# A change to a kernel

A Trainium2 kernel in raw Bass. Each change is traced through the code before it is run; then its result is given, and at the end why.

## The inputs

From the reference program:

~~~python
D_MODEL = 2048
BATCH = 1
SEQ = 512
DEPTH = 1
DEC_BATCH = 8
DEC_SEQ = 4
PAST_LEN = 2048
PAGE_SIZE = 128
N_HEADS = 8
HEAD_DIM = 128
ATTN_WIDTH = N_HEADS * HEAD_DIM
N_KV_HEADS = 2
GROUP = N_HEADS // N_KV_HEADS
KV_WIDTH = N_KV_HEADS * HEAD_DIM
IDX_HEADS = 16
IDX_DIM = 64
TOPK_MAX = 256
QBLOCK = 128
ROPE_THETA = 10000.0
CONV_WIDTH = D_MODEL - ATTN_WIDTH
CONV_KERNEL = 31
D_FF = -(-8 * D_MODEL // (3 * 256)) * 256
EPS = 1e-6
SPLIT_SIZES = (ATTN_WIDTH, KV_WIDTH, KV_WIDTH, IDX_HEADS * IDX_DIM, IDX_DIM, IDX_HEADS, 2 * CONV_WIDTH)
IN_WIDTH = sum(SPLIT_SIZES)
kernel_name = 'dsa_conformer_hybrid_step'
_gather_rows = jax.vmap(lambda rows, idx: rows[idx])
_drawn_inputs = setup_inputs
def setup_inputs(seed: int = 0) -> dict:
    key = jax.random.key(seed)
    ks = jax.random.split(key, 20)
    f32 = jnp.float32
    n_pages = PAST_LEN // PAGE_SIZE
    n_pool = (DEC_BATCH * n_pages * 5) // 4
    def nrm(k, shape, s):
        return jax.random.normal(k, shape, f32) * s
    page_table = jax.random.permutation(ks[6], n_pool)[:DEC_BATCH * n_pages].reshape(DEC_BATCH, n_pages).astype(jnp.int32)
    return {
        'x_prompt': nrm(ks[0], (BATCH, SEQ, D_MODEL), 1.0),
        'x_sample': nrm(ks[1], (DEC_BATCH, DEC_SEQ, D_MODEL), 1.0),
        'cache_k': nrm(ks[2], (DEPTH, n_pool, PAGE_SIZE, N_KV_HEADS, HEAD_DIM), 1.0),
        'cache_v': nrm(ks[3], (DEPTH, n_pool, PAGE_SIZE, N_KV_HEADS, HEAD_DIM), 1.0),
        'cache_idx_k': nrm(ks[4], (DEPTH, n_pool, PAGE_SIZE, IDX_DIM), 1.0),
        'state_conv': nrm(ks[5], (DEPTH, DEC_BATCH, CONV_KERNEL - 1, CONV_WIDTH), 0.5),
        'page_table': page_table,
        'norm_attn': 1.0 + nrm(ks[7], (DEPTH, D_MODEL), 0.05),
        'w_in': nrm(ks[8], (DEPTH, D_MODEL, IN_WIDTH), D_MODEL ** -0.5),
        'conv_dw': nrm(ks[9], (DEPTH, CONV_KERNEL, CONV_WIDTH), CONV_KERNEL ** -0.5),
        'conv_dw_bias': nrm(ks[10], (DEPTH, CONV_WIDTH), 0.02),
        'conv_ln_g': 1.0 + nrm(ks[11], (DEPTH, CONV_WIDTH), 0.05),
        'conv_ln_b': nrm(ks[12], (DEPTH, CONV_WIDTH), 0.02),
        'w_out': nrm(ks[13], (DEPTH, D_MODEL, D_MODEL), D_MODEL ** -0.5),
        'norm_ffn': 1.0 + nrm(ks[14], (DEPTH, D_MODEL), 0.05),
        'w_gate': nrm(ks[15], (DEPTH, D_MODEL, D_FF), D_MODEL ** -0.5),
        'w_up': nrm(ks[16], (DEPTH, D_MODEL, D_FF), D_MODEL ** -0.5),
        'w_down': nrm(ks[17], (DEPTH, D_FF, D_MODEL), D_FF ** -0.5),
        'norm_final': 1.0 + nrm(ks[18], (D_MODEL,), 0.05),
    }
def setup_inputs(seed=0):
    import zlib
    import numpy as np
    out = dict(_drawn_inputs(seed))
    spreads = {}
    factors = {'conv_dw_bias': 3.185, 'conv_ln_b': 6.484}
    for name, (base, spread) in spreads.items():
        noise = np.random.default_rng([zlib.crc32(name.encode()), seed]).standard_normal(out[name].shape)
        drawn = base * np.exp(spread * noise) if base else spread * noise
        out[name] = __import__('jax').numpy.asarray(drawn.astype(out[name].dtype))
    for name, factor in factors.items():
        out[name] = (out[name] * factor).astype(out[name].dtype)
    return out
~~~

## The kernel

This version passes the check below. Parts that the changes do not touch are left out, as marked.

~~~python
from contextlib import ExitStack, contextmanager
import numpy as np
import concourse.bass as bass
from concourse import mybir
F32 = mybir.dt.float32
F32R = mybir.dt.float32r
BF16 = mybir.dt.bfloat16
I32 = mybir.dt.int32
ALU = mybir.AluOpType
ACT = mybir.ActivationFunctionType
AX = mybir.AxisListType
P = 128
D = 2048
SEQ = 512
B, T = 8, 4
NS = B * T
NT = SEQ + NS
HALF = NT // 2
KT = D // P
NH, NKV, HD = 8, 2, 128
GRP = NH // NKV
IH, ID = 16, 64
PAST, PAGE = 2048, 128
NPG = PAST // PAGE
CW_, CK = 1024, 31
CT = CW_ // P
DFF = 5632
EPS = 1e-6
KP_, KS_ = min(256, SEQ // 4), min(256, (PAST + T) // 4)
INVALID, TAKEN, MASKED = -3.0e38, -3.3e38, -1.0e30
ISCALE = float(ID) ** -0.5 * float(IH) ** -0.5
ASCALE = float(HD) ** -0.5
# ... lines 33 to 39 stand in the diff
RING = 4
IB = 4
SLOTS, RSLOTS = 16, 12
SPP = 2
# ... lines 44 to 46 left out
P_QI = 0
P_U = P_QI + 4
P_Q = P_U + 8
P_K = P_Q + 4
P_V = P_K + 1
P_OUT = P_V + 1
P_FFN = P_OUT + KT // 2
P_CH = CJ + KT // 2
P_ALL = P_FFN + CH * P_CH
M_U, M_OUT, M_FFN, M_ALL = 2 * P_U + 1, 2 * P_OUT + 1, 2 * P_FFN + 1, 2 * P_ALL + 1
NCONST = 14
SEG = PAST // 4
SGW = SEG + NS
RB = 32
NB = SGW // RB
PAD = 16
NSK = PAST + NS
SW = [P * (i + 1) for i in range(4)]
SO = [0, 0, 256, 640]
BO = [0, 128, 384, 768]
# ... lines 67 to 70 left out
        self.fill = p + (2 + q) // RING + 1
        self.first = isinstance(p, int) and self.n < RING
class Chain:
    def __init__(self, eng, sem):
        self.eng, self.sem, self.n, self.reg = eng, sem, 0, 0
    def link(self, ins):
        ins.then_inc(self.sem, 1)
        self.n += 1
        self.eng.wait_ge(self.sem, self.n + self.reg)
# ... lines 80 to 87 left out
def build(nc, a, o):
    with ExitStack() as ctx:
        def sem(name):
            return ctx.enter_context(nc.semaphore(name))
        base = -(-nc.sbuf_base // 32) * 32
        ctx.enter_context(nc.sbuf_tensor("fence", [P, 53194], F32))
        def at(name, shape, dt, offset):
            return nc.alloc_sbuf_tensor_at(name, shape, dt, offset=base + offset)
# ... lines 96 to 101 left out
        ident = at("ident", [P, P], F32, C0)
# ... lines 103 to 107 left out
        S0 = C0 + 2816
# ... lines 109 to 112 left out
        biasP = at("biasP", [P, 1280], BF16, S0 + 31040)
# ... lines 114 to 118 left out
        kiT = at("kiT", [P, NT], F32, S0 + 47552)
        scP = at("scP", [P, 1152], F32, S0 + 49728)
        scS = at("scS", [P, SGW], F32, S0 + 54336)
# ... lines 122 to 129 left out
        R0 = S0 + 62656
# ... lines 131 to 135 left out
        rowselF = at("rowselF", [P, 2, P], F32, R0 + 24576)
        causF = at("causF", [P, P], F32, R0 + 25600)
# ... lines 138 to 140 left out
        vecA = at("vecA", [16, P], F32, S0 + 30208)
        cwN = at("cwN", [CK, CW_], F32, S0 + 26112)
        diag = at("diag", [P, 5, P], F32, S0 + 45376)
        idxN = at("idxN", [P, IB, NPG, ID], F32, R0)
# ... lines 145 to 150 stand in the diff
        hsel = at("hsel", [IH, P], F32, S0 + 30080)
        tsel = at("tsel", [P, NS], F32, S0 + 30592)
        tailm = at("tailm", [NS, NS], F32, S0 + 30720)
        rt = at("rt", [P, NT], F32, R0 + 23936)
        gbuf = at("gbuf", [P, SEQ + CK - 1 + B * (CK - 1 + T)], F32, R0)
        y = at("y", [P, CT, NT], F32, R0 + 3264)
        ga = at("ga", [P, NT], F32, R0 + 20672)
        sg = at("sg", [P, NT], F32, R0 + 22848)
        tg = at("tg", [P, P], F32, R0 + 26112)
        stN = at("stN", [120, 2, CW_], F32, S0)
        stT = at("stT", [P, CT, B * (CK - 1)], F32, S0 + 8192)
        cout = at("cout", [CK - 1 + NS, CW_], F32, S0 + 26880)
        tapS = at("tapS", [P, B, T, CK], F32, S0 + 17408)
        y2 = at("y2", [P, SEQ], F32, S0 + 21760)
        tap = at("tap", [P, 2, SEQ], F32, S0 + 49728)
        vT = at("vT", [P, NKV, NT], F32, S0 + 49728)
        kN = at("kN", [P, 5, 256], F32, S0 + 38848)
        mu = at("mu", [P, NT], F32, S0 + 21760)
        rl = at("rl", [P, NT], F32, S0 + 23936)
        sq = at("sq", [P, 2, NT], F32, S0 + 49728)
        pP = at("pP", [P, 3, SEQ], F32, S0 + 36672)
        pPT = at("pPT", [P, 2, 4, P], F32, S0 + 42816)
        ring_pages = at("ring_pages", [P, RSLOTS, 4, 256], F32, 0)
        own_pages = at("own_pages", [P, SLOTS - RSLOTS, 4, 256], F32, R0)
        late_pages = at("late_pages", [P, 4, 4, 256], F32, S0)
        kpT = [at("kpT0", [P, 2, NKV, 512], F32, R0 + 16384), at("kpT1", [P, 2, NKV, 512], F32, S0 + 54336)]
# ... lines 177 to 193 left out
        page = at("page", [P, B * NPG], I32, R0 + 27136)[64:65, :]
        m8 = at("m8", [P, 4, 8], F32, S0 + 36416)
        ps = ctx.enter_context(nc.psum_tensor("ps", [P, 8, 512], F32))
# ... lines 197 to 199 left out
        s_ev = sem("s_ev")
# ... lines 201 to 208 left out
        s_dve, s_pool = sem("s_dve"), sem("s_pool")
        s_wt, s_wtc = sem("s_wt"), sem("s_wtc")
        s_is, s_ir, s_ia = sem("s_is"), sem("s_ir"), sem("s_ia")
        s_caus = sem("s_caus")
        s_page = sem("s_page")
        s_ik = [sem(f"s_ik{i}") for i in range(IB)]
        s_iks = [sem(f"s_iks{i}") for i in range(IB)]
        s_it, s_ic = sem("s_it"), sem("s_ic")
        s_dt, s_dr, s_hs, s_xs = sem("s_dt"), sem("s_dr"), sem("s_hs"), sem("s_xs")
        s_st, s_stt, s_stc = sem("s_st"), sem("s_stt"), sem("s_stc")
        s_sg, s_conv, s_tg, s_tt, s_co = sem("s_sg"), sem("s_conv"), sem("s_tg"), sem("s_tt"), sem("s_co")
        s_tap, s_add = sem("s_tap"), sem("s_add")
        s_smul, s_ssum = sem("s_smul"), sem("s_ssum")
        s_topk = sem("s_topk")
        s_bias = sem("s_bias")
# ... lines 224 to 256 left out
        ic = a["cache_idx_k"][0]
        NPOOL = ic.shape[0]
        block = ctx.enter_context(nc.Block())
        def halves(ap):
            return ap.rearrange("p (h n) -> p h n", h=2)
# ... lines 262 to 270 left out
        def pv_bank(kv):
            rows = ps[:, (4, 7)[kv], 0:P].rearrange("p (b v g t) -> p b v g t", b=4, v=NKV, g=GRP)
            return rows[:, :, kv, :, :].rearrange("p b g t -> p g b t")
        def mixed(x, kv, g):
            c0 = SEQ + 4 * T * g
            return x[:, GRP * kv:GRP * kv + GRP, c0:c0 + 4 * T].rearrange("p g (b t) -> p g b t", b=4)
        def rows_out(eng, dst, src, last, width, sem_done):
            eng.copy(dst[:, 0:4, :], src.rearrange("p (i d) -> p i d", i=4))
            eng.copy(dst[0:NS, 4, :], last).then_inc(sem_done, 1)
# ... lines 280 to 292 stand in the diff
            s = n % SLOTS if n < 48 else n - 44
            return ring_pages[:, s, :, :] if s < RSLOTS else own_pages[:, s - RSLOTS, :, :]
        def turned_keys(q, kv):
# ... lines 296 to 298 left out
        def page_numbers(eng, g, k0, k1):
            at0 = [64 * g + NPG * (m % 4) + 4 * (m // 4) for m in range(16)]
            return [[eng.value_load(page[0:1, p + k:p + k + 1], min_val=0, max_val=NPOOL - 1) for k in range(k0, k1)]
                    for p in at0]
        def page_chunks(eng, k0, k1, landed, late):
            eng.wait_ge(s_page, 16)
            numbers = page_numbers(eng, 0, k0, k1)
            eng.wait_ge(s_mm, 2 * M_OUT)
            for n in list(range(48)) + list(range(60, 64)) + list(range(48, 60)):
                g, v = n // 32, n // 16 % 2
                if n == 32:
                    numbers = page_numbers(eng, 1, k0, k1)
                if n == RSLOTS:
                    eng.wait_ge(s_mix, CT)
                if SLOTS <= n < 48:
                    eng.wait_ge(s_chunk, 2 * (n - SLOTS + 1))
                elif 48 <= n < 60:
                    eng.wait_ge(s_chunk, 2 * (n - 12 + 1))
                for k in range(k0, k1):
                    eng.dma_start(page_slot(n)[:, k, :],
                                  (kc, vc)[v][bass.ds(numbers[n % 16][k - k0], 1), :, :].rearrange("a s d -> (a s) d")
                                  ).then_inc(landed[n % SLOTS] if n < 60 else late, 16)
        @block.sync
        def _(sp):
            def load(u, src, k=UK, cols=P):
                if not u.first:
                    sp.wait_ge(s_lo, u.n - RING + 1)
                sp.dma_start(raw[:, u.slot, 0:k, 0:cols], src).then_inc(s_raw[u.slot], 16)
            def col(w, c, hf):
                return w[:, UK * hf:UK * hf + UK, bass.ds(c, P)]
            sp.dma_start(ident[:, :], a["c_ident"]).then_inc(s_vec, 16)
            sp.dma_start(vecA[:, :], a["norm_attn"][0].rearrange("(k p) -> k p", p=P)).then_inc(s_vec, 16)
            for i in range(5):
                sp.dma_start(xN[i][0:tok[i], :], x_rows[i]).then_inc(s_xn[i], 16)
            sp.wait_ge(s_xn[3], 16)
# ... lines 334 to 338 left out
            with sp.Fori(1, 4) as i:
                for q in range(4):
                    load(Unit(P_QI + i, q), col(w_in, COL_QI + 256 * i + P * (q // 2), q % 2))
            def conv_input(i):
                for q in range(4):
# ... lines 344 to 351 stand in the diff
                for q in range(4):
                    load(Unit(P_Q + i, q), col(w_in, COL_Q + 256 * i + P * (q // 2), q % 2))
            for q in range(8):
                load(Unit(P_K, q), col(w_in, COL_K + P * (q // 2), q % 2))
            page_chunks(sp, 0, SPP, s_pg, s_late)
            def residual(i, s):
                sp.dma_start(xTr[:, s, :], xT_dram[:, bass.ds(2 * i + s, 1), :].rearrange("p a n -> p (a n)")
                             ).then_inc(s_xr[s], 16)
            sp.wait_ge(s_chunk, 2 * 36)
            for q in range(4):
                load(Unit(P_OUT, q), col(w_out, P * (q // 2), (1 - q, q % 2)[q // 2]))
            sp.wait_ge(s_sp[0], 32)
            sp.wait_ge(s_sp[1], 32)
            sp.wait_ge(s_gl, 4)
            for s in range(2):
                residual(0, s)
            with sp.Fori(1, 8) as i:
                for q in range(4):
                    load(Unit(P_OUT + i, q), col(w_out, 256 * i + P * (q // 2), q % 2))
                    if q % 2:
                        sp.wait_ge(s_ev, M_OUT + 2 * i + q // 2 - 1)
                        residual(i, q // 2)
            sp.dma_start(gfN[:, :], a["norm_final"].rearrange("(k p) -> k p", p=P)).then_inc(s_gf, 16)
# ... lines 375 to 385 left out
            for i in range(5):
                dst = o["y_prompt"][0][P * i:P * i + P, :] if i < 4 else o["y_sample"].rearrange("b t d -> (b t) d")
                for half, done, n in ((0, s_ya, 2 * i + 4), (1, s_yd, 2 * i + 2)):
                    sp.wait_ge(done, n)
                    sp.dma_start(dst[:, D // 2 * half:D // 2 * half + D // 2],
                                 yo[0:tok[i], i, D // 2 * half:D // 2 * half + D // 2]).then_inc(s_yo, 16)
            sp.wait_ge(s_yo, 160)
            sp.wait_ge(s_kio, 32)
            sp.wait_ge(s_cvo, 48)
            sp.wait_ge(s_ko, 32)
            sp.wait_ge(s_vo, 32)
        @block.gpsimd
        def _(pool):
# ... lines 399 to 403 left out
            pool.dma_start(page, a["page_table"].rearrange("(o b) n -> o (b n)", o=1)).then_inc(s_page, 16)
            nc.gpsimd.memset(ones[:, :], 1.0).then_inc(s_pool, 1)
            nc.gpsimd.memset(qpad[:, :, :, :], 0.0).then_inc(s_pool, 1)
            nc.gpsimd.memset(stat[:, :], EPS).then_inc(s_pool, 1)
# ... lines 408 to 413 left out
                pool.wait_ge(s_xe, 5 * (kb + 1))
                pool.dma_start(xT_dram[:, 4 * kb:4 * kb + 4, :], xT[:, kb % 2, :, :]).then_inc(s_sp[kb % 2], 16)
            pool.wait_ge(s_xl, 20)
# ... lines 417 to 433 stand in the diff
            pool.wait_ge(s_wtc, 2)
            pool.dma_start(stN[:, :, :], a["state_conv"][0].rearrange("(a b) s c -> (b s) a c", a=2)).then_inc(s_st, 16)
            pool.dma_start(o["conv_sample"][0][:, 0:CK - 1 - T, :], a["state_conv"][0][:, T:CK - 1, :]
# ... lines 437 to 441 left out
            def tap_sums(c, a0, a1):
                for k in range(max(a0, 1), a1):
                    n = (NA - 1) * c + k
                    pool.wait_ge(s_tap, NA * c + k + 1)
                    if k >= 2:
                        pool.wait_ge(s_add, n - 1)
                    nc.gpsimd.tensor_tensor(y2[:, :], y2[:, :], tap[:, (k - 1) % 2, :], ALU.add).then_inc(s_add, 1)
            def sampled_products(c):
                pool.wait_ge(s_tg, c + 1)
                if not (isinstance(c, int) and c == 0):
                    pool.wait_ge(s_ssum, 2 * c)
                for t in range(T):
                    nc.gpsimd.tensor_tensor(tapS[:, :, t, :], gs[:, :, t:t + CK], cw[:, bass.ds(c, 1), :].to_broadcast(
                        [P, B, CK]), ALU.mult).then_inc(s_smul, 1)
            pool.wait_ge(s_lo, 4 * P_U + 6)
            for q in range(4):
                low(Unit(P_U, 4 + q))
# ... lines 459 to 467 left out
            pool.wait_ge(s_co, CT)
# ... lines 469 to 471 left out
            def lows(p):
# ... lines 473 to 480 left out
            for c in range(CT):
                nc.gpsimd.tensor_tensor(y[:, c, :], y[:, c, :], rl[:, :], ALU.mult).then_inc(s_yn, 1)
# ... lines 483 to 492 left out
        def _(act):
# ... lines 494 to 504 left out
            act.wait_ge(s_pool, 3)
            act.wait_ge(s_ct, 1)
            nc.scalar.copy(vec[:, 0:16], ps[:, 0, 0:16]).then_inc(s_cc, 1)
# ... lines 508 to 534 left out
            nc.scalar.copy(vec[:, 16:56], ps[:, 4, 0:40]).then_inc(s_cc, 1)
            nc.scalar.copy(cw[:, :, :], ps[:, 5, 0:CT * CK].rearrange("p (c k) -> p c k", c=CT)).then_inc(s_cc, 1)
            for q in range(4, 6):
                hi(Unit(-1, 2 + q))
            def hi4(p):
                for q in range(4):
# ... lines 541 to 546 stand in the diff
                    act.wait_ge(s_is, n + 1)
                    if n >= 2:
                        act.wait_ge(s_ia, n - 1)
                    nc.scalar.activation(rel[:, n % 2, 0:SW[i]], ps[:, 4 + n % 4, 0:SW[i]], ACT.Relu).then_inc(s_ir, 1)
                    n += 1
            act.wait_ge(s_nt, 1)
            act.wait_ge(s_xl, 20)
# ... lines 554 to 576 stand in the diff
            def state_rows(c):
                act.wait_ge(s_tt, c + 1)
                nc.scalar.copy(cout[:, bass.ds(c * P, P)], ps[0:CK - 1 + NS, 6, 0:P]).then_inc(s_co, 1)
            def tap_products(c, a0, a1):
                for k in range(a0, a1):
                    if k >= 3:
                        act.wait_ge(s_add, (NA - 1) * c + k - 2)
                    if k == 0:
                        dst = y2[:, :]
                    else:
                        dst = tap[:, (k - 1) % 2, :]
                    nc.scalar.activation(dst, gbuf[:, ND + k:ND + k + SEQ], ACT.Copy,
                                         scale=cw[:, bass.ds(c, 1), ND + k]).then_inc(s_tap, 1)
            def conv_highs(i):
                act.wait_ge(s_tg, i)
                if not (isinstance(i, int) and i == 1):
                    act.wait_ge(s_conv, CN * (i - 1))
                for q in range(4):
                    tap_products(i - 1, NA * q // 4, NA * (q + 1) // 4)
                    hi(Unit(P_U + i, 4 + q))
            def conv_step(i):
                conv_highs(i)
                sigmoid_gate(M_U + 2 * i + 1)
# ... lines 600 to 625 left out
            act.wait_ge(s_ysl, CT)
            act.wait_ge(s_mm, 2 * M_OUT)
            for c in range(CT):
                nc.scalar.copy(xhi[:, 8 + c, :], y[:, c, :]).then_inc(s_yh, 1)
# ... lines 630 to 760 left out
        def _(dve):
            ve = nc.vector
            ch = Chain(dve, s_dve)
# ... lines 764 to 767 left out
            def x_low(n):
                kb, i = divmod(n, 5)
                dve.wait_ge(s_xh, n + 1)
                dst = (slice(None), slice(4 * kb, 4 * kb + 4), slice(P * i, P * i + tok[i]))
# ... lines 772 to 823 left out
            def rope(dst, slot, m, before, cos, sin, width):
# ... lines 825 to 827 left out
                for p0 in range(0, P, r):
                    q0 = p0 + r if p0 // r % 2 == 0 else p0 - r
                    ins = ve.tensor_tensor(rt2[p0:p0 + r], acc(slot, q0, q0 + r), sin[p0:p0 + r], ALU.mult)
                ins.then_inc(s_ev, 1)
                dve.wait_ge(s_ev, m + 1)
                ve.tensor_tensor(dst, dst, rt2, ALU.add).then_inc(s_proj, 1)
            def pair(p, first, second, mid=None, lows=True):
                if lows:
                    lo(Unit(p, 4))
                    lo(Unit(p, 5))
                dve.wait_ge(s_mm, 4 * p + 4)
                first()
                if mid:
                    mid()
                if lows:
                    lo(Unit(p, 6))
                    lo(Unit(p, 7))
                dve.wait_ge(s_mm, 4 * p + 6)
                second()
# ... lines 847 to 854 left out
            ve.tensor_scalar(wiP[:, :, :], ps[:, 7, 0:64].rearrange("p (i h) -> p i h", i=4), ISCALE, None, ALU.mult
                             ).then_inc(s_wtc, 1)
            dve.wait_ge(s_wtc, 1)
            n = 0
            for i in range(1, 4):
                for hh in range(IH):
                    dve.wait_ge(s_ir, n + 1)
                    dst = scP[:, SO[i]:SO[i] + SW[i]]
                    if hh == 0:
                        ve.tensor_scalar(dst, rel[:, n % 2, 0:SW[i]], wiP[:, i, 0:1], None, ALU.mult).then_inc(s_ia, 1)
                    else:
                        dve.wait_ge(s_ia, n)
                        ve.scalar_tensor_tensor(dst, rel[:, n % 2, 0:SW[i]], wiP[:, i, hh:hh + 1], dst,
# ... lines 868 to 879 stand in the diff
                r = slice(64 * par, 64 * par + 64)
                for b in range(B):
                    last = ve.scalar_tensor_tensor(wsel[r, b, par, T * b:T * b + T], ps[r, 7, T * b:T * b + T],
                                                   ISCALE, tsel[r, T * b:T * b + T], ALU.mult, ALU.mult)
            last.then_inc(s_wtc, 1)
# ... lines 885 to 892 stand in the diff
                for i in range(1, 4):
# ... lines 894 to 912 stand in the diff
            def taps(c, k0, k1):
                for k in range(k0, k1):
                    wk = cw[:, bass.ds(c, 1), k]
                    if k == 0:
                        ve.tensor_scalar(even_taps, gbuf[:, 0:SEQ], wk, vec[:, bass.ds(32 + c, 1)], ALU.mult, ALU.add
                                         ).then_inc(s_conv, 1)
                    elif k == 1:
                        ve.tensor_scalar(odd_taps, gbuf[:, 1:1 + SEQ], wk, None, ALU.mult).then_inc(s_conv, 1)
                    else:
                        dst = odd_taps if k % 2 else even_taps
                        dve.wait_ge(s_conv, CN * c + k - 1)
                        ve.scalar_tensor_tensor(dst, gbuf[:, k:k + SEQ], wk, dst, ALU.mult, ALU.add
                                                ).then_inc(s_conv, 1)
            def convolved(c):
                taps(c, ND // 2, ND)
                ys = y[:, bass.ds(c, 1), SEQ:NT].rearrange("p a n -> p (a n)")
                dve.wait_ge(s_smul, T * c + T)
                ve.reduce_sum(ys, tapS[:, :, :, :].rearrange("p b t k -> p (b t) k"), AX.X).then_inc(s_ssum, 1)
                dve.wait_ge(s_ssum, 2 * c + 1)
                ve.tensor_scalar(ys, ys, vec[:, bass.ds(32 + c, 1)], None, ALU.add).then_inc(s_ssum, 1)
                yp = y[:, bass.ds(c, 1), 0:SEQ].rearrange("p a n -> p (a n)")
                dve.wait_ge(s_conv, CN * c + ND)
                dve.wait_ge(s_add, (NA - 1) * c + NA - 1)
                ve.tensor_tensor(yp, odd_taps, y2[:, :], ALU.add).then_inc(s_conv, 1)
                dve.wait_ge(s_conv, CN * c + ND + 1)
                ve.tensor_tensor(yp, even_taps, yp, ALU.add).then_inc(s_conv, 1)
            def gated(c):
                if not (isinstance(c, int) and c == 0):
                    dve.wait_ge(s_conv, CN * c)
                ve.tensor_copy(gs[:, :, 0:CK - 1], stT[:, bass.ds(c, 1), :].rearrange("p a (b s) -> p (a b) s", b=B))
                dve.wait_ge(s_sg, c + 1)
                ve.tensor_tensor(gbuf[:, CK - 1:CK - 1 + SEQ], ga[:, 0:SEQ], sg[:, 0:SEQ], ALU.mult)
                ch.link(ve.tensor_tensor(gs[:, :, CK - 1:], ga[:, SEQ:].rearrange("p (b t) -> p b t", b=B),
                                         sg[:, SEQ:].rearrange("p (b t) -> p b t", b=B), ALU.mult))
                if not (isinstance(c, int) and c == 0):
                    dve.wait_ge(s_tt, c)
                ve.tensor_copy(tg[:, 0:CK - 1], gbuf[:, SEQ:SEQ + CK - 1])
                ve.tensor_copy(tg[:, CK - 1:CK - 1 + NS].rearrange("p (b t) -> p b t", b=B), gs[:, :, CK - 1:]).then_inc(s_tg, 1)
            def plain(dst, slot):
                ve.tensor_tensor(dst, acc(slot), rs2, ALU.mult).then_inc(s_ev, 1)
            def topk_sample(first, rounds):
                with dve.Fori(0, rounds) as r:
                    topk_round(first + r)
            def topk_round(r):
                ve.max(m8[:, 0, :], scS[:, :]).then_inc(s_topk, 1)
                dve.wait_ge(s_topk, T0 + 2 * r + 1)
                ve.tensor_copy(tops[:, bass.ds(8 * r, 8)], m8[:, 0, :])
                ve.match_replace(scS[:, :], m8[:, 0, :], scS[:, :], TAKEN).then_inc(s_topk, 1)
                topk_waits(T0 + 2 * r + 2)
            def pair_lists():
                for s in range(1, 4):
                    last = ve.tensor_copy(lists[:, s - 1, :], tops[NS * s:NS * s + NS, :])
# ... lines 965 to 975 left out
            def cut_value():
# ... lines 977 to 980 left out
                for s in range(1, 4):
                    last = ve.tensor_copy(vn[NS * s:NS * s + NS, 0:1], vn[0:NS, 0:1])
# ... lines 983 to 989 left out
            def running_counts(k):
                d = 1 << k
                src, dst = cum[k % 2], cum[1 - k % 2]
                ch.link(ve.tensor_tensor(dst[:, :, PAD:], src[:, :, PAD:], src[:, :, PAD - d:PAD + RB - d], ALU.add))
            def block_counts():
                ch.link(ve.tensor_copy(blk[:, 0, PAD:], cum[1][:, :, PAD + RB - 1]))
                for k in range(5):
                    d = 1 << k
                    src, dst = blk[:, k % 2, :], blk[:, 1 - k % 2, :]
                    ch.link(ve.tensor_tensor(dst[:, PAD:], src[:, PAD:], src[:, PAD - d:PAD + NB - d], ALU.add))
            def segment_needs():
                for s in range(3):
                    last = ve.tensor_copy(sel4[:, s:s + 1], blk[NS * s:NS * s + NS, 1, PAD + NB - 1:PAD + NB])
# ... lines 1003 to 1005 left out
                for s in range(4):
                    last = ve.tensor_copy(vn[NS * s:NS * s + NS, 1:2], need4[:, s:s + 1])
                ch.link(last)
            def chosen_bias():
                rank, mark = cum[1][:, :, PAD:], cum[0][:, :, PAD:]
                keys = scK[:, :].rearrange("p (b n) -> p b n", b=NB)
                ch.link(ve.tensor_tensor(rank, rank, blk[:, 1, PAD - 1:PAD - 1 + NB].unsqueeze(2).to_broadcast([P, NB, RB]),
                                         ALU.add))
                ch.link(ve.tensor_scalar(rank, rank, vn[:, 1:2], None, ALU.is_le))
                ch.link(ve.scalar_tensor_tensor(mark, keys, vn[:, 0:1], rank, ALU.is_equal, ALU.mult))
                ch.link(ve.scalar_tensor_tensor(rank, keys, vn[:, 0:1], mark, ALU.is_gt, ALU.max))
# ... lines 1017 to 1038 stand in the diff
            topk_sample(R1, 4)
            R1 += 4
            rope_pair(P_Q + 1, qT, 2, 11, c1, s1, HD, lows=False)
            topk_sample(R1, 2)
            R1 += 2
            dve.wait_ge(s_sums, 2)
            ve.tensor_scalar(halves(mu[:, :]), ps[:, 6:8, 0:HALF], 1.0 / CW_, None, ALU.mult).then_inc(s_mu, 1)
# ... lines 1046 to 1054 stand in the diff
                pair_lists()
                sort_lists(128)
            def first_counts():
                equal_marks()
# ... lines 1059 to 1063 left out
            rope_pair(P_Q + 3, qT, 6, 15, c1, s1, HD, mid=join_lists, lows=False)
# ... lines 1065 to 1076 left out
            for kv in range(NKV):
                last = ve.tensor_copy(
                    qpad[:, :, kv, 16 * kv:16 * kv + 16].rearrange("p b (g t) -> p g b t", g=GRP),
                    qT[:, GRP * kv:GRP * kv + GRP, SEQ:NT].rearrange("p g (b t) -> p g b t", b=B))
            last.then_inc(s_qp, 1)
            for x in range(32 + 4):
                if x < 32:
# ... lines 1084 to 1090 left out
                    ve.tensor_scalar(stat[:, 24 + x % 4:25 + x % 4], stat[:, 36 + x % 4:37 + x % 4], -ASCALE, None,
                                     ALU.mult).then_inc(s_nm, 1)
# ... lines 1093 to 1164 left out
            def ffn_dve(c, last):
# ... lines 1166 to 1179 left out
                def add(j, s):
# ... lines 1181 to 1212 left out
        def _(pe):
# ... lines 1214 to 1232 left out
            def pair(p):
                tile(p, 0)
                tile(p, 1)
            pe.wait_ge(s_vec, 16 * 2)
            te.transpose(ps[:, 0, 0:16], vecA[:, :], ident[0:16, 0:16]).then_inc(s_ct, 1)
# ... lines 1238 to 1251 left out
            for kb in range(4):
# ... lines 1253 to 1258 left out
                if kb == 2:
                    pe.wait_ge(s_pool, 1)
# ... lines 1261 to 1267 left out
                    te.transpose(ps[:, 4, 0:40], vecN[:, :], ident[0:40, 0:40])
                    for c in range(CT):
                        ins = te.transpose(ps[:, 5, CK * c:CK * c + CK], cwN[:, P * c:P * c + P], ident[0:CK, 0:CK])
                    ins.then_inc(s_ct, 1)
            tile(P_QI, 1)
            with pe.Fori(1, 4) as i:
                pair(P_QI + i)
            pe.wait_ge(s_proj, 1)
# ... lines 1276 to 1281 stand in the diff
            for i in range(1, 4):
                for hh in range(IH):
                    if n >= 4:
                        pe.wait_ge(s_ir, n - 3)
                    p0 = 64 * (hh % 2)
                    te.matmul(ps[:, 4 + n % 4, 0:SW[i]], qT[p0:p0 + 64, hh // 2, P * i:P * i + P],
                              kiT[p0:p0 + 64, 0:SW[i]], start=True, stop=True).then_inc(s_is, 1)
                    n += 1
            pe.wait_ge(s_ir, 3 * IH)
            for i in range(4):
                te.transpose(ps[:, 4, ID * i:ID * i + ID], kiT[0:64, P * i:P * i + P], ident[0:64, 0:64])
# ... lines 1293 to 1344 stand in the diff
            def new_state(c):
                pe.wait_ge(s_tg, c + 1)
                if not (isinstance(c, int) and c == 0):
                    pe.wait_ge(s_co, c)
                te.transpose(ps[:, 6, 0:P], tg[:, :], ident[:, :]).then_inc(s_tt, 1)
            pair(P_U)
            with pe.Fori(1, CT) as i:
                tile(P_U + i, 0)
# ... lines 1353 to 1358 left out
            pe.wait_ge(s_conv, CN * CT)
            pe.wait_ge(s_ssum, 2 * CT)
            pe.wait_ge(s_co, CT)
# ... lines 1362 to 1367 left out
            for c in range(CT):
# ... lines 1369 to 1372 left out
                ins.then_inc(s_sqm, 1) if c < CT - 1 else ins.then_inc(s_sums, 1)
# ... lines 1374 to 1438 left out
            for g in range(2):
# ... lines 1440 to 1442 left out
                for c in range(5):
                    w = SEG if c < 4 else NS
                    r0, c0 = NS * min(c, 3), SEG * (c // 4)
# ... lines 1446 to 1474 left out
                for c in range(4):
# ... lines 1476 to 1485 left out
                    for k in range(4):
                        for b in range(4):
                            ins = te.matmul(ps[32 * b:32 * b + 32, 7, 0:256], pST[:, 4 * c + k, 32 * b:32 * b + 32],
                                            page_slot(n0 + b)[:, k, :], start=(c == 0 and k == 0), stop=False,
                                            skip_group_check=True)
# ... lines 1491 to 1568 left out
def constants():
# ... lines 1570 to 1572 left out
    for n, width in ((0, HD), (2, ID)):
        half = width // 2
# ... lines 1575 to 1606 left out
~~~

## The check

Each version is built for the chip and then run in the instruction-level simulator with its race detector on. The run must end, and the outputs must be finite and agree with the reference within bounds. A version can fail by a data race, a semaphore race, a deadlock, NaN or inf, wrong values, a read of memory that it has not written, or a refusal by the build. The simulator fills memory that was never written with NaN and refuses most reads of bytes that still belong to an earlier tile.

## Change 1, to the kernel above

~~~diff
--- before.py
+++ after.py
@@ -33,7 +33,7 @@
 COL_Q, COL_K, COL_V, COL_QI, COL_KI = 0, 1024, 1280, 1536, 2560
 COL_U = COL_KI + ID + IH
 KIW = ID + IH
-EARLY = 12
+FIRST = 11
 NA = 10
 ND = CK - NA
 CN = ND + 2
@@ -145,6 +145,8 @@
         idxT = at("idxT", [P, 2, NPG // 2, P], F32, R0 + 16384)
         kiN = at("kiN", [P, 5, ID], F32, R0 + 24576)
         rel = at("rel", [P, 2, 512], F32, S0 + 17408)
+        relI = [rel, at("rel1", [P, 2, 512], F32, S0 + 54336)]
+        relT = at("relT", [64, B, NS], F32, R0 + 25856)
         wT = at("wT", [IH, NT], F32, S0 + 21760)
         qiS = at("qiS", [P, B, 2, IH, T], F32, S0 + 23936)
         wsel = at("wsel", [P, B, 2, NS], F32, S0 + 28032)
@@ -280,13 +282,21 @@
         def store_rows(eng, prompt, sample, src, sem_done):
             eng.dma_start(prompt.rearrange("(i p) d -> p i d", p=P), src[:, 0:4, :]).then_inc(sem_done, 16)
             eng.dma_start(sample, src[0:NS, 4, :]).then_inc(sem_done, 16)
-        def index_pages(eng, b, g0, g1, landed):
-            if b >= IB:
-                eng.wait_ge(s_it, 2 * (b - IB + 1))
-            with eng.Fori(g0, g1) as g:
+        def index_pages(eng, b, landed):
+            with eng.Fori(0, NPG) as g:
                 pg = eng.value_load(page[0:1, bass.ds(b * NPG + g, 1)], min_val=0, max_val=NPOOL - 1)
                 eng.dma_start(idxN[:, b % IB, bass.ds(g, 1), :].rearrange("p a d -> p (a d)"),
                               ic[bass.ds(pg, 1), :, :].rearrange("a s d -> (a s) d")).then_inc(landed[b % IB], 16)
+        def index_numbers(eng, g0):
+            return [[eng.value_load(page[0:1, b * NPG + g:b * NPG + g + 1], min_val=0, max_val=NPOOL - 1)
+                     for g in range(g0, g0 + NPG // 2)] for b in range(IB, B)]
+        def late_index_pages(eng, numbers, g0, landed):
+            for b in range(IB, B):
+                eng.wait_ge(s_it, 2 * (b - IB + 1))
+                for g in range(NPG // 2):
+                    eng.dma_start(idxN[:, b % IB, g0 + g, :],
+                                  ic[bass.ds(numbers[b - IB][g], 1), :, :].rearrange("a s d -> (a s) d")
+                                  ).then_inc(landed[b % IB], 16)
         def page_slot(n):
             if n >= 60:
                 return late_pages[:, n - 60, :, :]
@@ -344,8 +354,8 @@
                     load(Unit(P_U + i, q), col(w_in, COL_U + P * i + CW_ * (q // 2), q % 2))
             conv_input(0)
             sp.wait_ge(s_page, 16)
-            for b in range(IB, B):
-                index_pages(sp, b, NPG // 2, NPG, s_iks)
+            numbers = index_numbers(sp, NPG // 2)
+            late_index_pages(sp, numbers, NPG // 2, s_iks)
             with sp.Fori(1, 8) as i:
                 conv_input(i)
             with sp.Fori(0, 4) as i:
@@ -417,17 +427,20 @@
             pool.wait_ge(s_ssq, 5)
             pool.wait_ge(s_caus, 1)
             pool.wait_ge(s_ct, 2)
+            nc.gpsimd.memset(wsel[:, :, :, :], 0.0).then_inc(s_pool, 1)
+            nc.gpsimd.memset(qiS[:, :, :, :, :], 0.0).then_inc(s_pool, 1)
             for dst, name in ((hsel, "c_hsel"), (tsel, "c_tsel"), (tailm, "c_tail")):
                 pool.dma_start(dst[:, :], a[name]).then_inc(s_const, 16)
             pool.wait_ge(s_page, 16)
-            for b in range(B):
-                index_pages(pool, b, 0, NPG if b < IB else NPG // 2, s_ik)
-                if b == IB - 1:
-                    pool.wait_ge(s_ia, 3 * IH)
-                    for i in range(1, 4):
-                        v = scP[:, SO[i] + SW[i] - P:SO[i] + SW[i]]
-                        nc.gpsimd.affine_select(out=v, in_=v, compare_op=ALU.is_ge, fill=INVALID, base=0,
-                                                pattern=[[-1, P]], channel_multiplier=1).then_inc(s_pool, 1)
+            for b in range(IB):
+                index_pages(pool, b, s_ik)
+            numbers = index_numbers(pool, 0)
+            pool.wait_ge(s_ia, 3 * IH)
+            for i in range(1, 4):
+                v = scP[:, SO[i] + SW[i] - P:SO[i] + SW[i]]
+                nc.gpsimd.affine_select(out=v, in_=v, compare_op=ALU.is_ge, fill=INVALID, base=0,
+                                        pattern=[[-1, P]], channel_multiplier=1).then_inc(s_pool, 1)
+            late_index_pages(pool, numbers, 0, s_ik)
             pool.wait_ge(s_nc, 1)
             store_rows(pool, o["idx_k_prompt"][0, 0], o["idx_k_sample"][0].rearrange("b t d -> (b t) d"), kiN, s_kio)
             pool.wait_ge(s_is, 3 * IH)
@@ -541,6 +554,19 @@
                     hi(Unit(p, 4 + q))
             with act.Fori(0, 4) as i:
                 hi4(P_QI + i)
+            def keys_turned(b, g):
+                act.wait_ge(s_it, 2 * b + g + 1)
+                if b >= 2:
+                    act.wait_ge(s_dt, 2 * (b - 1) + 1)
+                nc.scalar.copy(idxT[:, b % 2, 4 * g:4 * g + 4, :], ps[:, g, :].rearrange("p (k n) -> p k n", k=4)
+                               ).then_inc(s_ic, 1)
+            def relu_scores(b, c):
+                act.wait_ge(s_dt, 2 * b + c + 2)
+                if b >= 2:
+                    act.wait_ge(s_hs, 2 * (b - 1) + 1)
+                nc.scalar.activation(relI[b % 2][:, c, :], ps[:, (2, 6)[b % 2] + c, :], ACT.Relu).then_inc(s_dr, 1)
+            for g in range(2):
+                keys_turned(0, g)
             n = 0
             for i in range(1, 4):
                 for hh in range(IH):
@@ -554,23 +580,17 @@
             act.wait_ge(s_proj, 9)
             rows_out(nc.scalar, kiN, ps[:, 4, 0:4 * ID], ps[0:NS, 5, 0:ID], ID, s_nc)
             act.wait_ge(s_ia, 3 * IH)
+            act.wait_ge(s_dt, 1)
+            nc.scalar.activation(relT[:, :, :], ps[0:64, 6, 0:B * NS].rearrange("p (b n) -> p b n", b=B), ACT.Relu
+                                 ).then_inc(s_dr, 1)
             for b in range(B):
-                for g in range(2):
-                    act.wait_ge(s_it, 2 * b + g + 1)
-                    if b >= 2:
-                        act.wait_ge(s_dt, 3 * (b - 1))
-                    nc.scalar.copy(idxT[:, b % 2, 4 * g:4 * g + 4, :], ps[:, 5, :].rearrange("p (k n) -> p k n", k=4)
-                                   ).then_inc(s_ic, 1)
-                for c in range(3):
-                    n = 3 * b + c
-                    r, w = (P, 512) if c < 2 else (P // 2, NS)
-                    act.wait_ge(s_dt, n + 1)
-                    if n >= 2:
-                        act.wait_ge(s_hs, n - 1)
-                    nc.scalar.activation(rel[0:r, n % 2, 0:w], ps[0:r, 6 + n % 2, 0:w], ACT.Relu).then_inc(s_dr, 1)
+                for c in range(2):
+                    if b < B - 1:
+                        keys_turned(b + 1, c)
+                    relu_scores(b, c)
             for c in range(CT):
                 act.wait_ge(s_stt, c + 1)
-                nc.scalar.copy(stT[:, c, :], ps[:, 4 + c % 4, 0:240]).then_inc(s_stc, 1)
+                nc.scalar.copy(stT[:, c, :], ps[:, (6, 7, 0, 1)[c % 4], 0:240]).then_inc(s_stc, 1)
             def sigmoid_gate(m):
                 act.wait_ge(s_ev, m + 1)
                 nc.scalar.activation(sg[:, :], sg[:, :], ACT.Sigmoid).then_inc(s_sg, 1)
@@ -868,12 +888,12 @@
                                                 ALU.mult, ALU.add).then_inc(s_ia, 1)
                     n += 1
             dve.wait_ge(s_proj, 9)
-            ve.memset(wsel[:, :, :, :], 0.0)
-            ch.link(ve.memset(qiS[:, :, :, :, :], 0.0))
+            dve.wait_ge(s_pool, 5)
             for half in range(2):
                 for src in range(2):
-                    ve.tensor_copy(qiS[64 * half:64 * half + 64, :, half, src::2, :].rearrange("p b j t -> p j b t"),
+                    last = ve.tensor_copy(qiS[64 * half:64 * half + 64, :, half, src::2, :].rearrange("p b j t -> p j b t"),
                                    qT[64 * src:64 * src + 64, :, SEQ:NT].rearrange("p j (b t) -> p j b t", t=T))
+            last.then_inc(s_wtc, 1)
             dve.wait_ge(s_wt, 2)
             dve.wait_ge(s_const, 16 * NCONST)
             for par in range(2):
@@ -885,8 +905,7 @@
             def topk_waits(count):
                 dve.wait_ge(s_topk, count)
                 ve.tensor_copy(stat[:, 61:62], stat[:, 60:61])
-            dve.wait_ge(s_pool, 6)
-            with dve.Fori(0, KP_ // 8) as r:
+            def prompt_round(r):
                 for i in range(1, 4):
                     ve.max(m8[:, i, :], scP[:, SO[i]:SO[i] + SW[i]]).then_inc(s_topk, 1)
                 topk_waits(6 * r + 3)
@@ -894,19 +913,23 @@
                     v = scP[:, SO[i]:SO[i] + SW[i]]
                     ve.match_replace(v, m8[:, i, :], v, TAKEN).then_inc(s_topk, 1)
                 topk_waits(6 * r + 6)
-            for i in range(1, 4):
-                last = ve.tensor_scalar(biasP[:, BO[i]:BO[i] + SW[i]], scP[:, SO[i]:SO[i] + SW[i]],
-                                        0.5 * (INVALID + TAKEN), MASKED, ALU.is_gt, ALU.mult)
-            last.then_inc(s_bias, 1)
-            dve.wait_ge(s_hs, 3 * B)
+            def prompt_bias():
+                for i in range(1, 4):
+                    last = ve.tensor_scalar(biasP[:, BO[i]:BO[i] + SW[i]], scP[:, SO[i]:SO[i] + SW[i]],
+                                            0.5 * (INVALID + TAKEN), MASKED, ALU.is_gt, ALU.mult)
+                last.then_inc(s_bias, 1)
+            dve.wait_ge(s_pool, 8)
+            with dve.Fori(0, FIRST) as r:
+                prompt_round(r)
+            dve.wait_ge(s_hs, 2 * B + 1)
             ve.memset(scS[0:3 * NS, SEG:SGW], INVALID)
             for s in range(4):
                 rows = scS[NS * s:NS * s + NS, 0:SEG].rearrange("p (k r n) -> p k r n", r=2, n=P)
                 for par in range(2):
-                    ve.tensor_copy(rows[:, :, par, :],
-                                   ps[NS * par:NS * par + NS, s // 2, 256 * (s % 2):256 * (s % 2) + 256].rearrange(
-                                       "p (k n) -> p k n", k=2))
-            ch.link(ve.tensor_tensor(scS[3 * NS:P, SEG:SGW], ps[0:NS, 4, 0:NS], tailm[:, :], ALU.add))
+                    r0 = 2 * NS * (s // 2) + NS * par
+                    ve.tensor_copy(rows[:, :, par, :], ps[r0:r0 + NS, 4, 256 * (s % 2):256 * (s % 2) + 256].rearrange(
+                        "p (k n) -> p k n", k=2))
+            ch.link(ve.tensor_tensor(scS[3 * NS:P, SEG:SGW], ps[0:NS, 5, 0:NS], tailm[:, :], ALU.add))
             ch.link(ve.tensor_copy(scK[:, :], scS[:, :]))
             ve.memset(gbuf[:, 0:CK - 1], 0.0).then_inc(s_xs, 1)
             even_taps, odd_taps = ps[:, 4, 0:SEQ], ps[:, 5, 0:SEQ]
@@ -1017,22 +1040,28 @@
                 dve.wait_ge(s_cvo, 48)
                 ve.tensor_scalar(biasS[:, :].rearrange("p (b n) -> p b n", b=NB), rank, 0.5, MASKED, ALU.is_lt, ALU.mult
                                  ).then_inc(s_bias, 1)
-            def u_step(c, conv):
+            T0 = 6 * (KP_ // 8)
+            def u_step(c):
                 pair(P_U + c, lambda: plain(halves(ga[:, :]), 0), lambda: plain(halves(sg[:, :]), 1),
-                     mid=(lambda: taps(c - 1, 0, ND // 2)) if conv else None, lows=False)
-                if conv:
-                    convolved(c - 1)
+                     mid=lambda: taps(c - 1, 0, ND // 2), lows=False)
+                convolved(c - 1)
                 gated(c)
-                topk_round(EARLY + c)
-            T0 = 6 * (KP_ // 8)
-            topk_sample(0, EARLY)
+                for k in range(2):
+                    topk_round(2 * c - 2 + k)
+            def prompt_rounds(r0, r1):
+                for r in range(r0, r1):
+                    prompt_round(r)
             dve.wait_ge(s_stc, CT)
             dve.wait_ge(s_kio, 32)
             ch.link(ve.memset(tg[:, :], 0.0))
-            u_step(0, False)
+            pair(P_U, lambda: plain(halves(ga[:, :]), 0), lambda: plain(halves(sg[:, :]), 1),
+                 mid=lambda: prompt_rounds(FIRST, FIRST + 2), lows=False)
+            gated(0)
+            prompt_rounds(FIRST + 2, KP_ // 8)
+            prompt_bias()
             with ch.loop(1, CT, 1) as c:
-                u_step(c, True)
-            R1 = EARLY + CT
+                u_step(c)
+            R1 = 2 * CT - 2
             dve.wait_ge(s_tg, CT)
             rope_pair(P_Q, qT, 0, 9, c1, s1, HD, mid=lambda: taps(CT - 1, 0, ND // 2), lows=False)
             convolved(CT - 1)
@@ -1046,9 +1075,7 @@
             topk_sample(R1, 2)
             R1 += 2
             rope_pair(P_Q + 2, qT, 4, 13, c1, s1, HD, lows=False)
-            topk_sample(R1, 4)
-            R1 += 4
-            assert R1 == KS_ // 8
+            topk_sample(R1, KS_ // 8 - R1)
             dve.wait_ge(s_sqrt, 2)
             ve.reciprocal(rl[:, :], rl[:, :]).then_inc(s_rl, 1)
             def join_lists():
@@ -1276,6 +1303,21 @@
             for i in range(4):
                 ins = te.transpose(ps[:, 7, IH * i:IH * i + IH], wT[:, P * i:P * i + P], ident[0:IH, 0:IH])
             ins.then_inc(s_wt, 1)
+            def turn(b, g):
+                if g == 0:
+                    pe.wait_ge(s_ik[b % IB], 16 * (NPG if b < IB else NPG + NPG // 2))
+                    if b >= IB:
+                        pe.wait_ge(s_iks[b % IB], 16 * (NPG // 2))
+                if b:
+                    pe.wait_ge(s_ic, 2 * (b - 1) + g + 1)
+                for k in range(4):
+                    q = 8 * g + 2 * k
+                    ins = te.transpose(ps[:, g, P * k:P * k + P],
+                                       idxN[:, b % IB, q:q + 2, :].rearrange("p a d -> p (a d)"), ident[:, :])
+                ins.then_inc(s_it, 1)
+            pe.wait_ge(s_ev, M_U - 1)
+            for g in range(2):
+                turn(0, g)
             pe.wait_ge(s_proj, 9)
             pe.wait_ge(s_wtc, 1)
             n = 0
@@ -1293,52 +1335,46 @@
             te.transpose(ps[0:NS, 5, 0:ID], kiT[0:64, SEQ:NT], ident[0:64, 0:64]).then_inc(s_nt, 1)
             pe.wait_ge(s_const, 16 * NCONST)
             te.matmul(ps[:, 7, 0:NS], hsel[:, :], wT[:, SEQ:NT], start=True, stop=True).then_inc(s_wt, 1)
+            def scores(b, c):
+                pe.wait_ge(s_ic, 2 * b + c + 1)
+                if b:
+                    pe.wait_ge(s_dr, (2 * (b - 2) + c + 2) if b >= 2 else 1)
+                te.matmul(ps[:, (2, 6)[b % 2] + c, :], qiS[:, b, :, :, :].rearrange("p r h t -> p (r h t)"),
+                          idxT[:, b % 2, 4 * c:4 * c + 4, :].rearrange("p k n -> p (k n)"),
+                          start=True, stop=True).then_inc(s_dt, 1)
+            def head_sums(b):
+                pe.wait_ge(s_dr, 2 * b + 3)
+                for c in range(2):
+                    te.matmul(ps[64 * c:64 * c + 64, 4, :], wsel[:, b, :, :].rearrange("p r n -> p (r n)"),
+                              relI[b % 2][:, c, :], start=(b == 0), stop=(b == B - 1), skip_group_check=True
+                              ).then_inc(s_hs, 1)
             pe.wait_ge(s_nc, 1)
             pe.wait_ge(s_ev, M_U)
             pe.wait_ge(s_wtc, 2)
-            def head_sum(n):
-                b, c = divmod(n, 3)
-                pe.wait_ge(s_dr, n + 1)
-                if c < 2:
-                    te.matmul(ps[0:2 * NS, c, :], wsel[:, b, :, :].rearrange("p r n -> p (r n)"), rel[:, n % 2, :],
-                              start=(b == 0), stop=(b == B - 1)).then_inc(s_hs, 1)
+            for b in range(B):
+                ins = te.matmul(ps[0:64, 6, NS * b:NS * b + NS], qiS[0:64, b, 0, :, :].rearrange("p h t -> p (h t)"),
+                                kiT[0:64, SEQ:NT], start=True, stop=True)
+            ins.then_inc(s_dt, 1)
+            for b in range(B):
+                for c in range(2):
+                    if b < B - 1:
+                        turn(b + 1, c)
+                    scores(b, c)
+                if b == 0:
+                    pe.wait_ge(s_wtc, 3)
+                    for t in range(B):
+                        ins = te.matmul(ps[0:NS, 5, 0:NS], wsel[0:64, t, 0, :], relT[:, t, :], start=(t == 0),
+                                        stop=(t == B - 1))
+                    ins.then_inc(s_hs, 1)
                 else:
-                    te.matmul(ps[0:NS, 4, 0:NS], wsel[0:64, b, 0, :], rel[0:64, n % 2, 0:NS],
-                              start=(b == 0), stop=(b == B - 1)).then_inc(s_hs, 1)
-            for b in range(B):
-                pe.wait_ge(s_ik[b % IB], 16 * (NPG if b < IB else NPG + NPG // 2))
-                if b >= IB:
-                    pe.wait_ge(s_iks[b % IB], 16 * (NPG // 2))
-                for g in range(2):
-                    if b or g:
-                        pe.wait_ge(s_ic, 2 * b + g)
-                    for k in range(4):
-                        q = 8 * g + 2 * k
-                        ins = te.transpose(ps[:, 5, P * k:P * k + P],
-                                           idxN[:, b % IB, q:q + 2, :].rearrange("p a d -> p (a d)"), ident[:, :])
-                    ins.then_inc(s_it, 1)
-                pe.wait_ge(s_ic, 2 * b + 2)
-                for c in range(3):
-                    n = 3 * b + c
-                    if n >= 2:
-                        pe.wait_ge(s_dr, n - 1)
-                    if c < 2:
-                        te.matmul(ps[:, 6 + n % 2, :], qiS[:, b, :, :, :].rearrange("p r h t -> p (r h t)"),
-                                  idxT[:, b % 2, 4 * c:4 * c + 4, :].rearrange("p k n -> p (k n)"),
-                                  start=True, stop=True).then_inc(s_dt, 1)
-                    else:
-                        te.matmul(ps[0:64, 6 + n % 2, 0:NS], qiS[0:64, b, 0, :, :].rearrange("p h t -> p (h t)"),
-                                  kiT[0:64, SEQ:NT], start=True, stop=True).then_inc(s_dt, 1)
-                    if n >= 1:
-                        head_sum(n - 1)
-            head_sum(3 * B - 1)
+                    head_sums(b - 1)
+            head_sums(B - 1)
             pe.wait_ge(s_st, 16)
-            pe.wait_ge(s_xs, 1)
             for c in range(CT):
                 if c >= 4:
                     pe.wait_ge(s_stc, c - 3)
                 for half in range(2):
-                    ins = te.transpose(ps[:, 4 + c % 4, 120 * half:120 * half + 120], stN[:, half, P * c:P * c + P],
+                    ins = te.transpose(ps[:, (6, 7, 0, 1)[c % 4], 120 * half:120 * half + 120], stN[:, half, P * c:P * c + P],
                                        ident[0:120, 0:120])
                 ins.then_inc(s_stt, 1)
             pe.wait_ge(s_stc, CT)
~~~

### Trace

1. Hunks in order.
   - `EARLY` goes and `FIRST = 11` appears.
   - `relI` (second half at S0+54336) and `relT` (R0+25856) are added.
   - Index page loads are split into `index_pages`, `index_numbers` and `late_index_pages` (`idxN`, `s_ik`, `s_iks`, `s_it`).
   - SP and Pool call them. Pool also zeroes `wsel` and `qiS`, adding two to `s_pool`.
   - ACT gets `keys_turned` (banks 0, 1) and `relu_scores` (banks 2, 3, 6, 7), and `stT` copies from banks 6, 7, 0, 1.
   - DVE waits `s_pool` 5 and 8, adds a `s_wtc` increment, splits the prompt top-k into `prompt_round` and `prompt_bias`, and reads scores from banks 4 and 5.
   - The u phase now interleaves `prompt_rounds` and `prompt_bias` around `gated(0)`, and runs two sample rounds per step.
   - PE gets `turn`, `scores` and `head_sums`, and loses its wait on `s_xs`.

2. Space of the new tiles. `relI[1]` takes 2*512*4 = 4096 bytes, S0+54336 to S0+58432. It covers `scS` (544*4 = 2176 bytes). `scS` is first filled after `dve.wait_ge(s_hs, 2 * B + 1)`, which is 17. The increments are one for the tail plus 2 for each of 8 batches, 17 in all, and the last follows the last read of `relI[1]`. What else lies between 56512 and 58432 is in left-out lines.

3. `relT` takes 8*32*4 = 1024 bytes, R0+25856 to R0+26880. `kiN` ends at 24576+1280 = 25856, so they only touch. `rt` ends at R0+26112 and overlaps, but ACT has passed `act.wait_ge(s_proj, 9)` before writing `relT`. `tg` starts at R0+26112, and DVE zeroes it after `s_hs` 17, past the tail matmul's read. `page` starts at 27136.

4. Could the early `keys_turned(0, g)` hit `rt`, still used by the rope? It writes `idxT[:, 0]`, R0+16384 to R0+20480, and `rt` starts at R0+23936. `idxT[:, 1]` does reach `rt`, but is first written after `s_proj` 9. No clash.

5. Banks 0 and 1 at `turn(0, g)`. `M_U - 1` is 8, so eight of nine evacuations are counted. The ninth is a second tile, read from slot 1, while the turn uses banks 0 and 1. The definition of `acc` is left out; `scores` on banks 2 and 3 wait for `M_U`, consistent with slot 1 there.

6. The turn and score loop. For b=0, c=0: `turn(1, 0)` waits `s_ic` 1, then `scores(0, 0)` waits `s_ic` 1. ACT has produced 1 and 2 before the prompt scores. For b=4, c=0: `scores` waits `s_dr` 2*2+0+2 = 6, which is the tail relu plus five, that is batch 2's chunk 0. This is the last reader of bank 2. For b=7, c=1: `s_ic` 16 is the total of 8*2. `head_sums(7)` waits `s_dr` 17, the total of 1+16. On ACT, `keys_turned(2, 0)` waits `s_dt` 3, the tail plus both chunks of batch 0, so `idxT[:, 0]` is free. `relu_scores(2, c)` waits `s_hs` 3, the tail plus both sums of batch 0. The counts agree.

7. Head sums write 64 rows of bank 4 at partitions 0 and 64. By the Trainium skill's PSUM page a first matmul clears written bits only in the quadrants it writes, so the two groups in one bank do not disturb each other. The DVE read row, `2 * NS * (s // 2) + NS * par`, picks chunk s//2 and parity, matching the output rows.

8. Does dropping `pe.wait_ge(s_xs, 1)` free a bank too early? DVE reads banks 4 and 5 for `scS`; the state transposes now use 6, 7, 0, 1. Their last readers are covered by `s_dr` 17 and `s_ic` 16, both already passed. PE then waits `s_stc` CT before tiles of `P_U`. It closes.

9. Zeroing on Pool. `wsel` and `qiS` cover S0+23936 to S0+30080, overlapping `cwN`, whose transposes end at `s_ct` 2, awaited just before. `s_pool` is 3, then 5, then 8 after the three selects. DVE waits 5 before filling and 8 before the rounds. PE waits `s_wtc` 2 for `qiS` and 3 for `wsel`. Those agree.

10. Late pages. SP and Pool each hold 4*8 = 32 numbers, the size of the 16*2 lists in `page_numbers`. Batch 4 waits `s_it` 2, which PE produces before the prompt scores without needing those pages. No cycle there.

11. The deferred rounds. `prompt_round(11)` and `(12)` run in `mid` of `pair(P_U)`. Then come `gated(0)`, `prompt_rounds(13, 16)` and `prompt_bias()`. Semaphore `s_topk` stands at 6*16 = 96 at the end, equal to `T0`. Sample rounds number 14 in the loop and 32 in all by `KS_ // 8 - R1`. So the counting holds.

12. The lifetime of `scP` has grown past `gated(0)`. Who else owns its bytes? `scP` is S0+49728 to S0+54336. `tap` is declared `at("tap", [P, 2, SEQ], F32, S0 + 49728)`, to S0+53824: the same bytes.

13. When is `tap` first written? `gated(0)` ends with a copy to `tg` and `.then_inc(s_tg, 1)`. On ACT, `conv_highs(1)` does `act.wait_ge(s_tg, i)` with i=1 and skips the `s_conv` wait. Its q=0 pass calls `tap_products(0, 0, 2)`. k=0 writes `y2`; k=1 writes `tap[:, 0, :]`, S0+49728 to S0+51776, with no wait, as `s_add` is awaited only from k=3. That reaches `scP[:, 0:256]` and part of `scP[:, 256:640]`, tiles i=1 and i=2.

14. Meanwhile DVE, after that same increment, issues rounds 13, 14 and 15: each `ve.max` reads `scP` and each `ve.match_replace` writes it, then `prompt_bias` reads it. Nothing from these is awaited by the printed ACT path; `s_bias` is raised only at the end. Before the change all these accesses preceded `gated(0)` in DVE order, so `s_tg` covered them; that cover is gone. Lines 600 to 625 on ACT are left out, but the printed `conv_step` has no wait on `s_topk` or `s_bias`, and no changed line adds one.

15. Weighing. The unordered pair is ACT's write of `tap[:, 0, :]` against DVE's reads and writes of `scP`. Two engines touch the same SBUF bytes, with ACT's window opening as round 13 starts. Wrong selections would follow too, but the detector should meet the overlap first. The forecast is a data race.

Verdict before the run: it fails with a data race (chance of passing: 7 in 100).

### Result

The version failed with a data race.

~~~text
RaceCondition: Single-core race (core 0)
WRITE(relT_103) without proper synchronization with prior op READ(relT_103) which is PE instruction #1044, but this WRITE is only synchronized with PE instructions through #1033.
Prior Instruction I-8186 :  PE Matmult wait:S[s_wtc]>=3 out=[dt.float32@ps_set+2560:[[4096, 32], [1, 32]]] in=[dt.float32@relT_103_set:[[256, 64], [1, 32]], dt.float32@wsel_106_set:[[512, 64], [1, 32]]] start_tensor_calc=True stop_tensor_calc=False tile_size=(64, 32) tile_position=(0, 0) 
Current Instruction I-4170 : ACT Activation wait:S[s_dt]>=1 out=[dt.float32@relT_103_set:[[256, 64], [1, 256]]] in=[dt.float32@ps_set+3072:[[4096, 64], [1, 256]], 0, 1, 0] func=ActivationFunctionType.Relu  update:S[s_dr]++1
~~~

## Trying a fix

The message names two ops on `relT`: the prior one is PE's `start=True` tail matmul, #1044, behind `s_wtc` >= 3; the current one is ACT's Relu, behind `s_dt` >= 1, which covers PE only through #1033. The read ran before the write that should feed it. For b=0, `scores` skips its `s_dr` wait, `turn(1, c)` waits only on `s_ic`, and the new tail block waits only for `s_wtc` 3, raised by DVE. The Relu makes `s_dr` 1, so the tail must wait for that count; `scores(1, 0)` asks too late. Step 14's `tap`/`scP` overlap is the same kind of missing wait: ACT needs `prompt_bias` finished, which `s_bias` 1 says. Waiting in `conv_highs` keeps the deferred rounds in place.

~~~diff
--- before.py
+++ after.py
@@ -610,4 +610,5 @@
             def conv_highs(i):
                 act.wait_ge(s_tg, i)
+                act.wait_ge(s_bias, 1)
                 if not (isinstance(i, int) and i == 1):
                     act.wait_ge(s_conv, CN * (i - 1))
@@ -1363,4 +1364,5 @@
                 if b == 0:
                     pe.wait_ge(s_wtc, 3)
+                    pe.wait_ge(s_dr, 1)
                     for t in range(B):
                         ins = te.matmul(ps[0:NS, 5, 0:NS], wsel[0:64, t, 0, :], relT[:, t, :], start=(t == 0),
~~~

The Relu depends only on `s_ia`, `s_dt` 1 and earlier ACT work, so PE's wait for `s_dr` 1 closes no cycle and orders every `relT` read. DVE reaches `prompt_bias` after `gated(0)` on its own `s_topk` counts, so ACT's wait ends as well. Later passes find `s_bias` still at least 1. The remaining risk lies in left-out tiles under `relI[1]` and `idxT`, and in any left-out use of `s_bias`. Chance of passing: 82 in 100.

The patched version passed the check.

The run confirms both waits together; no run tested either alone, and no chip ran it. The `s_dr` wait cures the `relT` fault. "waits only on `s_ic`" is false: `turn(1, 0)` also waits `s_ik[1]`. The `s_bias` wait orders `tap` behind `prompt_bias` but also holds back `y2` and `hi`, giving up their overlap with rounds 13 to 15. Placed before the `k == 1` write, it would hold back less.

## Why change 1 failed

The rule is the code's: a consumer on another engine must wait on its producer's completion. Before the change the tail was the third chunk of each batch, and `head_sum(n)` began with `pe.wait_ge(s_dr, n + 1)`, so every read was covered.

The same rule holds for reused bytes: `tap` may be written only after the last access to `scP`.

A chip is exposed too: the Trainium skill's architecture page calls unsynchronised access to shared memory a real hazard, and PE could multiply stale bytes. Whether its timing would hit that is not run.

The trace in hindsight. The forecast was right, but by another cause than the reported one. Steps 12 to 14 decided it with `tap` over `scP`. Step 3 checked only what else owns `relT`'s bytes, and steps 6 and 9 checked counts without asking what orders ACT's write of `relT` before the b == 0 read. Step 15 is false: "The unordered pair is ACT's write of `tap[:, 0, :]`"; the reported pair is ACT's write and PE's read of `relT`, and it was met first.

The patched version orders `tap` behind `prompt_bias` as well. That race was not run alone. Step 2 is false where it says "What else lies between 56512 and 58432 is in left-out lines": `kpT[1]` is printed at S0+54336 and takes 2*2*512*4 = 8192 bytes, to S0+62528, so it covers all of `relI[1]`; only its first write is left out. Step 3 passed over `causF`, at R0+25600 to R0+26112, which overlaps `relT`. Steps 5 and 14 leaned on left-out lines.

To carry over. When a change gives a product its own buffer and its consumer leaves the common per-chunk loop, check that a wait before the consumer covers the producer's completion, directly or through a chain of waits, since the first trip may skip the wait that later trips carry.
